# A change to a kernel

A Trainium2 kernel in Tile. Each change is traced through the code before it is run; then its result is given, and at the end why.

## The inputs

From the reference program:

~~~python
D_MODEL = 1024
BATCH = 1
SEQ = 256
DEPTH = 1
HEAD_DIM = 64
FOX_HEADS = 8
NSA_HEADS = 8
NSA_KV_GROUPS = 2
NSA_HPG = NSA_HEADS // NSA_KV_GROUPS
FOX_WIDTH = FOX_HEADS * HEAD_DIM
NSA_WIDTH = NSA_HEADS * HEAD_DIM
NSA_KV_WIDTH = NSA_KV_GROUPS * HEAD_DIM
CMP_BLOCK = 32
CMP_STRIDE = 16
SEL_BLOCK = 64
SEL_TOPN = 16
WINDOW = 512
FOX_Q_BLOCK = 128
NSA_Q_BLOCK = 64
REL_BUCKETS = 32
REL_MAX_DIST = 128
N_EXPERTS = 32
TOP_K = 4
D_EXPERT = D_MODEL
SWIGLU_LIMIT = 7.0
SWIGLU_ALPHA = 1.702
MOE_BLOCK = 256
RMS_EPS = 1e-6
NEG = -1e30
BIG = 1e9
IN_SIZES = (FOX_WIDTH, FOX_WIDTH, FOX_WIDTH, FOX_HEADS, NSA_WIDTH,
            NSA_KV_WIDTH, NSA_KV_WIDTH, NSA_KV_WIDTH, NSA_KV_WIDTH, NSA_KV_WIDTH, NSA_KV_WIDTH,
            3 * NSA_HEADS, D_MODEL, D_MODEL)
IN_WIDTH = sum(IN_SIZES)
kernel_name = "hybrid_fox_nsa_moe_block"
_drawn_inputs = setup_inputs
def setup_inputs(seed: int = 0) -> dict:
    key = jax.random.key(seed)
    ks = jax.random.split(key, 32)
    f32 = jnp.float32
    L, D, E, F = DEPTH, D_MODEL, N_EXPERTS, D_EXPERT
    def nrm(k, shape, s):
        return jax.random.normal(k, shape, f32) * s
    return {
        "x": nrm(ks[0], (BATCH, SEQ, D), 1.0),
        "c": nrm(ks[1], (BATCH, D), 1.0),
        "w_ada": nrm(ks[2], (L, D, 6 * D), 0.5 * D ** -0.5),
        "b_ada": nrm(ks[3], (L, 6 * D), 0.02),
        "g_mix_pre": 1.0 + nrm(ks[4], (L, D), 0.05),
        "g_mix_post": 1.0 + nrm(ks[5], (L, D), 0.05),
        "w_in": nrm(ks[6], (L, D, IN_WIDTH), D ** -0.5),
        "b_forget": jax.random.uniform(ks[7], (L, FOX_HEADS), f32, 3.0, 6.0),
        "pe_k": nrm(ks[8], (L, CMP_BLOCK, HEAD_DIM), 0.5),
        "pe_v": nrm(ks[9], (L, CMP_BLOCK, HEAD_DIM), 0.5),
        "w_cmp_k": nrm(ks[10], (L, CMP_BLOCK * HEAD_DIM, HEAD_DIM), (CMP_BLOCK * HEAD_DIM) ** -0.5),
        "w_cmp_v": nrm(ks[11], (L, CMP_BLOCK * HEAD_DIM, HEAD_DIM), (CMP_BLOCK * HEAD_DIM) ** -0.5),
        "w_fox_proj": nrm(ks[12], (L, FOX_WIDTH, D), FOX_WIDTH ** -0.5),
        "w_nsa_proj": nrm(ks[13], (L, NSA_WIDTH, D), NSA_WIDTH ** -0.5),
        "w_mix_out": nrm(ks[14], (L, D, D), D ** -0.5),
        "rel_bias": nrm(ks[15], (REL_BUCKETS, NSA_HEADS), 0.5),
        "g_ffn_pre": 1.0 + nrm(ks[16], (L, D), 0.05),
        "g_ffn_post": 1.0 + nrm(ks[17], (L, D), 0.05),
        "w_router": nrm(ks[18], (L, D, E), D ** -0.5),
        "b_router": nrm(ks[19], (L, E), 0.01),
        "w_gate": nrm(ks[20], (L, E, D, F), D ** -0.5),
        "b_gate": nrm(ks[21], (L, E, F), 0.01),
        "w_up": nrm(ks[22], (L, E, D, F), D ** -0.5),
        "b_up": nrm(ks[23], (L, E, F), 0.01),
        "w_down": nrm(ks[24], (L, E, F, D), F ** -0.5),
        "b_down": nrm(ks[25], (L, E, D), 0.01),
    }
def setup_inputs(seed=0):
    import zlib
    import numpy as np
    out = dict(_drawn_inputs(seed))
    spreads = {}
    factors = {'pe_k': 8.0,
     'g_ffn_post': 4.176,
     'b_router': 3.065,
     'b_gate': 8.0,
     'b_up': 8.0,
     'b_down': 8.0}
    for name, (base, spread) in spreads.items():
        noise = np.random.default_rng([zlib.crc32(name.encode()), seed]).standard_normal(out[name].shape)
        drawn = base * np.exp(spread * noise) if base else spread * noise
        out[name] = __import__('jax').numpy.asarray(drawn.astype(out[name].dtype))
    for name, factor in factors.items():
        out[name] = (out[name] * factor).astype(out[name].dtype)
    return out
~~~

## The kernel

This version passes the check below. Parts that the changes do not touch are left out, as marked.

~~~python
import math
from contextlib import ExitStack
import numpy as np
import concourse.bass as bass
import concourse.tile as tile
from concourse import mybir
from concourse._compat import with_exitstack
F32 = mybir.dt.float32
F32R = mybir.dt.float32r
BF = mybir.dt.bfloat16
I32 = mybir.dt.int32
U32 = mybir.dt.uint32
AF = mybir.ActivationFunctionType
OP = mybir.AluOpType
AX = mybir.AxisListType
ET = mybir.EngineType
S, D = 256, 1024
KT = D // 128
NE, TOPK = 32, 4
NBUCKET, MAXDIST = 32, 128
# ... lines 21 to 28 stand in the diff
def shape_constants():
    c = np.zeros((128, C_NP), np.float32)
    f = np.zeros((128, C_NF), np.float32)
    p = np.arange(128)
    c[:, C_ID:C_ID + 128] = np.eye(128)
    f[:, C_U:C_U + 128] = p[:, None] <= p[None, :]
    f[:, C_CM + 128:C_CM + 256] = np.where(p[None, :] <= p[:, None], 0.0, NEG)
    c[:, C_IOTA:C_IOTA + 128] = p[None, :] + 1
    f[:, C_BD:C_BD + 8] = (p[:, None] // 16) == np.arange(8)[None, :]
# ... lines 38 to 47 stand in the diff
    b = np.zeros((32, 768), np.float32)
    dist = 255 - np.arange(384)
    n = np.maximum(dist, 0)
    large = 16 + (np.log(np.maximum(n, 1).astype(np.float32) / np.float32(16.0))
                  / np.float32(math.log(MAXDIST / 16)) * np.float32(16.0)).astype(np.int32)
    bucket = np.where(n < 16, n, np.minimum(large, NBUCKET - 1))
    ok = dist >= 0
    b[bucket[ok], np.arange(384)[ok]] = 1.0
    b[:8, 384:] = np.where(ok, 0.0, NEG)[None, :]
    return np.concatenate([c, f], 1), b
@with_exitstack
def block_kernel(ctx: ExitStack, tc: tile.TileContext, consts_d, buck_d, params_d, relb_d, x_d, xT_d, wada_d, win1_d, win2_d, win3_d,
                 wc_d, wfox_d, wnsa_d, wmix_d, wr_d, bias_d, wg_d, wu_d, wd_d, out_d):
    nc = tc.nc
    PS = bass.MemoryType.PSUM
    pers = ctx.enter_context(tc.tile_pool(name="pers", bufs=1, side="left"))
    pz = ctx.enter_context(tc.tile_pool(name="two", bufs=1, side="left"))
    A_BUFS, B_BUFS, C_BUFS, SPLITS = 7, 5, 3, 3
    poolA = ctx.enter_context(tc.tile_pool(name="strA", bufs=A_BUFS, side="left"))
    ring = [(poolA, "wa")] * A_BUFS
    ring_pos = [0]
    def stream(src, cut=False):
        pool, tag = ring[ring_pos[0] % len(ring)]
        ring_pos[0] += 1
        t = pool.tile([128, 2048], F32, name=tag, tag=tag, **({"bufs": SPLITS} if tag == "sp" else {}))
        n, cols = src.shape[1], src.shape[2]
        v = t[:, :n * cols].rearrange("p (a b) -> p a b", a=n)
        if cut:
            nc.sync.dma_start(v[:, :n // 2, :], src[:, :n // 2, :])
            nc.sync.dma_start(v[:, n // 2:, :], src[:, n // 2:, :])
        else:
            nc.sync.dma_start(v, src)
        return v
    def tile_of(src, n):
        return src.rearrange("p (n c) -> p n c", n=n)
    frA = ctx.enter_context(ExitStack())
    fa = frA.enter_context(tc.tile_pool(name="frA", bufs=1, side="right"))
# ... lines 85 to 87 left out
    fb = frB.enter_context(tc.tile_pool(name="frB", bufs=1, side="right"))
# ... lines 89 to 92 left out
    cst = pers.tile([128, C_NP], F32, name="cst")
    nc.sync.dma_start(cst, consts_d[:, :C_NP])
    xt = pers.tile([128, 2, D], F32, name="xt")
    nc.sync.dma_start(xt, x_d.rearrange("(i p) d -> p i d", p=128))
    ident = cst[:, C_ID:C_ID + 128]
    iota1 = cst[:, C_IOTA:C_IOTA + 128]
# ... lines 99 to 132 left out
        for _ in range(3):
# ... lines 134 to 137 left out
        nc.scalar.activation(scr, src, AF.Square, accum_out=ss)
# ... lines 139 to 145 left out
        ps = ps_pj("cbp")
# ... lines 147 to 151 left out
    ss = pers.tile([128, 2, 2], F32, name="xss")
    for i in range(2):
        for h in range(2):
            square_sum(xt[:, i, h * 512:(h + 1) * 512], xn[i][:, h * 512:(h + 1) * 512], ss[:, i, h:h + 1])
    rx = [rsqrt(ss[:, i], f"xrs{i}") for i in range(2)]
    for i in range(2):
        nc.scalar.mul(xn[i], xt[:, i, :], rx[i])
    pb = ps_t("bps")
    nc.tensor.matmul(pb[:8, :384], relb, buck[:, :384], start=True, stop=True)
    rrev = fb.tile([8, 384], F32, name="rrev", tag="p0", bufs=2)
    nc.vector.tensor_tensor(rrev, pb[:8, :384], buck[:8, 384:], op=OP.add)
    scr = tc.dram_tile([8, 384], F32, name="scr")
    nc.scalar.dma_start(scr, rrev)
    adaT = pers.tile([128, 48], F32, name="adaT")
    def ada(v, qs=range(4)):
        for q in qs:
            for r in range(2):
                n = 8 * v + 2 * q + r
                w = ada_w[v, q][:, r, :]
                nc.vector.tensor_tensor_reduce(out=w, in0=w, in1=cb_, scale=1.0,
                                               scalar=par[:, P_BADA + n:P_BADA + n + 1], op0=OP.mult, op1=OP.add,
                                               accum_out=adaT[:, n:n + 1])
    SH1, SC1, GA1, SH2, SC2, GA2 = (adaT[:, 8 * i:8 * i + 8] for i in range(6))
    a1 = pers.tile([128, KT], F32, name="a1")
    BLK = ["fk", "fq", "fv", "mf0", "mf1", "mn0", "mn1"]
    blk_w = {}
    def load_blk(i):
        blk_w[BLK[i]] = [stream(tile_of(win3_d[2 * i + h], 4)) for h in range(2)]
    nc.sync.dma_start(cstF, consts_d[:, C_NP:])
# ... lines 181 to 188 stand in the diff
    hlo = pz.tile([128, KT, S], F32R, name="hlo", tag="hzl")
    def split(w, n, cols):
        t = pz.tile([128, 2, 1024], F32R, name="wsp", tag="sp", bufs=SPLITS)
        hi, lo = t[:, 0, :], t[:, 1, :]
        hv = hi[:, :n * cols].rearrange("p (a b) -> p a b", a=n)
        lv = lo[:, :n * cols].rearrange("p (a b) -> p a b", a=n)
        nc.scalar.copy(hv, w)
        nc.vector.tensor_tensor(lv, w, hv.bitcast(F32), op=OP.subtract)
        return hv, lv
    def mm_T(ps, q, hv, lv):
        for k2 in range(2):
            kt = 2 * q + k2
            for ct in range(4):
                o = ps[ct // 2][:, (ct % 2) * 256:(ct % 2 + 1) * 256]
                c = slice(ct * 128, (ct + 1) * 128)
                nc.tensor.matmul(o, hv[:, k2, c], hhi[:, kt, :], start=(kt == 0 and ct % 2 == 0), stop=False,
                                 skip_group_check=True)
                nc.tensor.matmul(o, hv[:, k2, c], hlo[:, kt, :], start=False, stop=False, skip_group_check=True)
                nc.tensor.matmul(o, lv[:, k2, c], hhi[:, kt, :], start=False, stop=(kt == KT - 1),
                                 skip_group_check=True)
    def mm_N(ps, q, hv, lv):
        cols = hv.shape[2]
        for k2 in range(2):
            kt = 2 * q + k2
            for i in range(2):
                t = slice(i * 128, (i + 1) * 128)
                nc.tensor.matmul(ps[i][:, :cols], hhi[:, kt, t], hv[:, k2, :], start=(kt == 0), stop=False)
                nc.tensor.matmul(ps[i][:, :cols], hlo[:, kt, t], hv[:, k2, :], start=False, stop=False)
                nc.tensor.matmul(ps[i][:, :cols], hhi[:, kt, t], lv[:, k2, :], start=False, stop=(kt == KT - 1))
# ... lines 218 to 220 left out
        ps = [ps_pj("pjT") for _ in range(2)]
# ... lines 222 to 226 left out
        ps = [ps_pj("pjN") for _ in range(2)]
# ... lines 228 to 233 left out
    for q in range(4):
# ... lines 235 to 244 left out
        for k2 in range(2):
            kt = 2 * q + k2
            src = pt[:, k2 * 256:(k2 + 1) * 256]
# ... lines 248 to 273 left out
    nc.scalar.activation(lf, lf, AF.Exp, scale=-1.0)
    gts = fb.tile([128, 2, 24], F32, name="gts")
    nc.scalar.activation(gts, zg, AF.Exp, scale=-1.0)
# ... lines 277 to 306 left out
    def ev_cmp(b, ps):
        if b == 0:
            for a, (dst, off) in enumerate(((xpk, P_PEK), (xpv, P_PEV))):
                for par_ in range(2):
                    for g in range(2):
                        src = ps[64 * g:64 * g + 64, a, :]
# ... lines 313 to 341 left out
        def f(b, ps):
            nc.scalar.mul(dst[:, 2 * b:2 * b + 2, :], ps, 0.125)
        return f
    def ev_copy(dst):
        def f(b, ps):
            nc.vector.tensor_copy(dst[:, 2 * b:2 * b + 2, :], ps)
# ... lines 348 to 369 left out
    nc.vector.tensor_reduce(mc, lc, axis=AX.X, op=OP.max)
    nc.vector.tensor_tensor(lc, lc, mc[:, :, None].to_broadcast([128, 16, 16]), op=OP.subtract)
    nc.scalar.activation(lc, lc, AF.Exp)
    nc.vector.tensor_reduce(mc, lc, axis=AX.X, op=OP.add)
# ... lines 374 to 415 left out
    def attend(L, v, ops, first, last):
# ... lines 417 to 420 left out
        p0 = fb.tile([128, 2, 256], F32, name="p0", tag="p0", bufs=2)
# ... lines 422 to 427 left out
        for g in range(2):
            nc.tensor.matmul(ops[64 * g:64 * g + 64, 0:256], v(g, 0), p0[:, g, :], start=first, stop=False,
                             skip_group_check=True)
        for g in range(2):
            nc.tensor.matmul(ops[64 * g:64 * g + 64, 128:256], v(g, 1), p1[:, g, :], start=False, stop=last,
                             skip_group_check=True)
# ... lines 434 to 436 left out
    def nsa_pair(j):
        ops = ps_o("nO")
        nc.tensor.matmul(ops[:, :S], vbd[:, 2 * j:2 * j + 2, :].rearrange("p g d -> p (g d)"), pcT, start=True, stop=False,
                         skip_group_check=True)
# ... lines 441 to 447 left out
    def fox_pair(j):
        def decay(sps):
            for g in range(2):
                h = 2 * j + g
                for i, o, n in ((1, 0, 256), (0, 256, 128)):
                    nc.tensor.matmul(sps[:, g, o:o + n], hsn[:, h:h + 1].to_broadcast([128, 128]), XC[:, 0:n],
                                     start=False, stop=False, skip_group_check=True)
                    nc.tensor.matmul(sps[:, g, o:o + n], XC[:, i * 128:(i + 1) * 128],
                                     hs[:, h:h + 1].to_broadcast([128, n]), start=False, stop=True,
                                     skip_group_check=True)
# ... lines 458 to 465 left out
        def f(b, ps):
            (nc.scalar.copy if b else nc.vector.tensor_copy)(mg[:, 4 * c + 2 * b:4 * c + 2 * b + 2, :], ps)
# ... lines 468 to 517 left out
    for half in range(2):
        for br, ws in (("f", w_fox), ("n", w_nsa)):
            ps = ps_s("oP")
            for a in range(2):
                hv, lv = split(ws[a][:, :, half * 512:(half + 1) * 512], 2, 512)
                for k2 in range(2):
                    j = 2 * a + k2
                    for ct in range(4):
                        o = ps[:, ct // 2, (ct % 2) * 256:(ct % 2 + 1) * 256]
                        c = slice(ct * 128, (ct + 1) * 128)
                        nc.tensor.matmul(o, hv[:, k2, c], y_hi[br][:, j, :], start=(j == 0 and ct % 2 == 0), stop=False,
                                         skip_group_check=True)
                        nc.tensor.matmul(o, hv[:, k2, c], y_lo[br][:, j, :], start=False, stop=False,
                                         skip_group_check=True)
                        nc.tensor.matmul(o, lv[:, k2, c], y_hi[br][:, j, :], start=False, stop=(j == 3),
                                         skip_group_check=True)
            for b in range(2):
                n0 = 4 * half + 2 * b
                src = ps[:, b, :].rearrange("p (a t) -> p a t", a=2)
# ... lines 537 to 558 left out
    def route(src, h, i, buf, acc):
# ... lines 560 to 563 left out
        for g in range(4):
            nc.tensor.matmul(acc[32 * g:32 * g + 32, i * 128:(i + 1) * 128], wr2[:, 4 * h + g, :],
                             buf[:, g * 128:(g + 1) * 128], start=(h == 0 and i == 0), stop=(h == 1),
                             skip_group_check=True, tile_position=(0, 32 * g))
# ... lines 568 to 588 left out
    fe = frE.enter_context(tc.tile_pool(name="frE", bufs=1, side="right", reuse_waits="tile"))
# ... lines 590 to 593 left out
    for h in range(2):
        parts = {}
        for a, i in [(0, 0), (0, 1), (1, 0), (1, 1), (2, 0), (3, 0), (2, 1), (3, 1)]:
# ... lines 597 to 599 left out
            with ExitStack() as order:
                if (a, i) == (2, 1):
                    order.enter_context(tc.issue_after(last.ins))
                for k2 in range(2):
# ... lines 604 to 607 left out
                    last = nc.tensor.matmul(mx[i][:, h, :], zhi[:, kt, t], lv[:, k2, :], start=False,
                                            stop=(kt == KT - 1))
        for i in range(2):
            square_sum(mx[i][:, h, :], ps_o("sq"), ss[:, i, h:h + 1])
            nc.vector.tensor_tensor(mgs[h][:, i, :], mx[i][:, h, :], G1[:, h * 512:(h + 1) * 512], op=OP.mult)
        for i in range(2):
            route(mgs[h][:, i, :], h, i, fe.tile([128, 512], F32, name="mTc", tag="mTc", bufs=2), prm)
    r1 = [rsqrt(ss[:, i], f"mrs{i}") for i in range(2)]
    prl = gather_groups(prm, fe, "rMp")
    ss2 = pers.tile([128, 2, 2], F32, name="yss")
    for i in range(2):
        for b in range(2):
            c = slice(b * 512, (b + 1) * 512)
            nc.vector.scalar_tensor_tensor(xt[:, i, c], mgs[b][:, i, :], r1[i], xt[:, i, c], op0=OP.mult, op1=OP.add)
            square_sum(xt[:, i, c], ps_pj("sq"), ss2[:, i, b:b + 1])
    for i in range(2):
        nc.vector.scalar_tensor_tensor(xlg[:, i, :], prl[:, i * 32:i * 32 + 32], r1[i], xlg[:, i, :], op0=OP.mult,
                                       op1=OP.add)
    r2 = [rsqrt(ss2[:, i], f"yrs{i}") for i in range(2)]
    lg = pers.tile([128, 2, 32], F32, name="lg")
    for i in range(2):
        nc.vector.scalar_tensor_tensor(lg[:, i, :], xlg[:, i, :], r2[i], rcb, op0=OP.mult, op1=OP.add)
    v8 = pers.tile([128, 2, 8], F32, name="v8")
    i8 = pers.tile([128, 2, 8], U32, name="i8")
    for i in range(2):
        nc.vector.max(v8[:, i, :], lg[:, i, :])
# ... lines 634 to 640 stand in the diff
        nc.vector.tensor_tensor(oh[:, i], cst[:, C_IOTA:C_IOTA + 32][:, :, None].to_broadcast([128, 32, 4]),
# ... lines 642 to 648 stand in the diff
    nc.tensor.matmul(pq[:, 0:32], ub[:, 0, :], Mb[:, 0, :], start=True, stop=True)
    nc.tensor.matmul(pq[:, 32:64], ub[:, 1, :], Mb[:, 0, :], start=True, stop=False)
    nc.tensor.matmul(pq[:, 32:64], ub[:, 0, :], Mb[:, 1, :], start=False, stop=True)
    nc.tensor.matmul(pq[:, 64:96], ub[:, 1, :], Mb[:, 0, :], start=True, stop=False)
    nc.tensor.matmul(pq[:, 64:96], ub[:, 1, :], Mb[:, 1, :], start=False, stop=True)
    pos = pers.tile([128, 2, 32], F32, name="pos")
    nc.vector.tensor_tensor(pos, pq[:, :64].rearrange("p (i e) -> p i e", i=2), M, op=OP.mult)
    cnt = pers.tile([1, 32], I32, name="cnt")
    nc.vector.tensor_copy(cnt, pq[0:1, 64:96])
    cmaxf = pers.tile([1, 1], F32, name="cmaxf")
    nc.vector.tensor_reduce(cmaxf, pq[0:1, 64:96], axis=AX.X, op=OP.max)
    cmax = pers.tile([1, 1], I32, name="cmax")
# ... lines 661 to 664 left out
    ring[:] = ([(poolB, "wb")] * 3 + [(poolA, "wa")] * 5 + [(poolC, "wc")] * C_BUFS + [(poolA, "wa")] * 2
               + [(poolB, "wb")] * 2 + [(pz, "sp")] * SPLITS)
    ring_pos[0] = 0
    mo = ctx.enter_context(tc.tile_pool(name="moe", bufs=1, side="right", reuse_waits="tile"))
    pm = ctx.enter_context(tc.tile_pool(name="psM", bufs=1, space=PS))
    res = {}
    def new_yacc():
        res["y"] = pz.tile([128, 2, D], F32, name="yacc", tag="hzh")
        nc.gpsimd.memset(res["y"], 0.0)
    def ps_w(name="pw"):
        return pm.tile([128, 512], F32, name=name, tag="pw", bufs=4)
    def ps_x(name="px"):
        return pm.tile([128, 512], F32, name=name, tag="px", bufs=2)
# ... lines 678 to 693 stand in the diff
                else:
                    dve = nc.vector.tensor_scalar(xg[:, kt, :], src, a2[:, kt:kt + 1], SH2[:, kt:kt + 1], op0=OP.mult,
                                                  op1=OP.add)
        return pe, act_, dve
    def glu(gps, act):
        n = act.shape[1]
        nc.vector.tensor_scalar(act, gps, LIMIT, None, op0=OP.min)
        sgm = mo.tile([128, 512], F32, name="sgm", tag="sgm")[:, :n]
        nc.scalar.activation(sgm, act, AF.Sigmoid, scale=ALPHA)
        nc.vector.tensor_tensor(act, act, sgm, op=OP.mult)
    def lift(ups, act):
        nc.vector.tensor_scalar(ups, ups, -LIMIT, LIMIT, op0=OP.max, op1=OP.min)
        nc.vector.scalar_tensor_tensor(act, ups, 1.0, act, op0=OP.add, op1=OP.mult)
    def weigh(dps, wsl, hi, lo):
        nc.scalar.activation(hi, dps, AF.Copy, scale=wsl)
        nc.vector.scalar_tensor_tensor(lo, dps, wsl, hi.bitcast(F32), op0=OP.mult, op1=OP.subtract)
    def add_slots(ps, ys, st, i, h, start, stop):
        for n in range(2):
            nc.tensor.matmul(ps, st[:, i * 128:(i + 1) * 128], ys[n][:, h * 512:(h + 1) * 512],
                             start=(start and n == 0), stop=(stop and n == 1))
    def combine(ys, st):
        for i in range(2):
            for h in range(2):
                cps = ps_c("cc")
# ... lines 718 to 781 stand in the diff
        return [stream(rows_src(w[e], 2 * a, 2), cut=w is wd_d and e == NE - 1 and a == 3) for a in range(4)]
    first = [stream(rows_src(wg_d[0], 2 * a, 2)) for a in (2, 3)]
    ahead = {}
    for w, e in ((wu_d, 0), (wg_d, 1), (wu_d, 1), (wd_d, 0)):
        ahead[w.name, e] = load_w(w, e)
    two = []
    for a, tag in enumerate(("hzh", "hzl")):
        t = pz.tile([128, 2, D], F32, name="w" + tag, tag=tag)
# ... lines 790 to 889 stand in the diff
        with tc.If(nc.values_load(cmax, min_val=0, max_val=S) > 128, preferred_fallthrough_block=False):
# ... lines 891 to 904 stand in the diff
    nc.scalar.activation(s4, e4, AF.Sigmoid, scale=-1.0)
    nc.scalar.activation(e4, e4, AF.Sigmoid)
    nc.vector.reciprocal(s4, s4)
    nc.vector.tensor_tensor(e4, e4, s4, op=OP.mult)
    den = pers.tile([128, 2], F32, name="den")
# ... lines 910 to 934 stand in the diff
            load_ada(5, (q,))
            ada(5, (q,))
# ... lines 937 to 943 stand in the diff
                    nc.tensor.transpose(pt[:, k * 128:(k + 1) * 128],
# ... lines 945 to 973 stand in the diff
            nc.vector.tensor_tensor(yg[i][:, c], total[i, h], G2[:, c], op=OP.mult)
    r = [rsqrt(ss[:, i], f"ors{i}") for i in range(2)]
    for i in range(2):
        for h in range(2):
            c = slice(h * 512, (h + 1) * 512)
            nc.vector.scalar_tensor_tensor(xt[:, i, c], yg[i][:, c], r[i], xt[:, i, c], op0=OP.mult, op1=OP.add)
            nc.sync.dma_start(out_d[i * 128:(i + 1) * 128, c], xt[:, i, c])
def kernel(**inputs):
    import concourse.bacc as _bacc
    from concourse.bass_utils import run_bass_kernel_spmd as _run
    a = {k: np.asarray(v) for k, v in inputs.items()}
    f = lambda n: np.ascontiguousarray(a[n][0])
    col = lambda v: np.ascontiguousarray(v.reshape(-1, 128).T)
    rep = lambda v: np.broadcast_to(v.reshape(1, -1), (128, v.size))
    def pe(v):
        w = v.reshape(16, 2, 64).transpose(2, 1, 0).reshape(64, 32)
        return np.concatenate([w, w], 0)
    c, b = shape_constants()
    params = np.concatenate([col(a["c"][0]), col(a["b_ada"][0]), col(a["g_mix_pre"][0]), col(a["g_mix_post"][0]),
                             col(a["g_ffn_pre"][0]), col(a["g_ffn_post"][0]), pe(a["pe_k"][0]), pe(a["pe_v"][0]),
# ... lines 994 to 998 left out
    nq = cut("nq", 512).reshape(D, 2, 4, 64).transpose(0, 2, 1, 3).reshape(D, 512)
    w_in = np.concatenate([cut("vsl", 128), cut("vwn", 128), cut("ff", 8), cut("ng", 24),
# ... lines 1001 to 1003 left out
    def tiles(v, k, cols):
        v = v.reshape(*v.shape[:-2], v.shape[-2] // (128 * k), k, 128, v.shape[-1] // cols, cols)
        v = np.moveaxis(v, (-5, -2, -3, -4, -1), (-5, -4, -3, -2, -1))
        return v.reshape(*v.shape[:-2], k * cols)
    w_ada = tiles(a["w_ada"][0].T, 2, D)[:, 0]
    w_in3 = tiles(w_in[:, 1312:], 4, 512).transpose(1, 0, 2, 3).reshape(14, 128, 2048)
    experts = lambda n: tiles(a[n][0], 2, D)[:, :, 0]
    mats = lambda v: tiles(v, 2, D)[:, 0]
    arrays = {
        "consts": c, "bucket_consts": b, "params": params, "rel_bias": a["rel_bias"],
        "x": a["x"][0], "xT": tiles(a["x"][0].T, KT, S)[0, 0], "w_ada": w_ada,
        "w_in1": tiles(w_in[:, :800], 2, 800)[:, 0], "w_in2": tiles(w_in[:, 800:1312], 2, 512)[:, 0], "w_in3": w_in3, "w_cmp": np.concatenate([cmpw("w_cmp_k"), cmpw("w_cmp_v")], 1),
        "w_fox_proj": mats(a["w_fox_proj"][0]),
# ... lines 1017 to 1023 stand in the diff
    feed, args = {}, []
    for n, v in arrays.items():
        v = np.ascontiguousarray(v)
        feed[f"in_{n}_dram"] = v
        args.append(nc.dram_tensor(f"in_{n}_dram", v.shape, mybir.dt.from_np(v.dtype), kind="ExternalInput").ap())
    args.append(nc.dram_tensor("out_0_dram", (S, D), F32, kind="ExternalOutput").ap())
    with tile.TileContext(nc) as tc:
        block_kernel(tc, *args)
    r = _run(nc, [feed], core_ids=[0])
    return r.results[0]["out_0_dram"].reshape(1, S, D)
~~~

## The check

Each version is built for the chip and then run in the instruction-level simulator with its race detector on. The run must end, and the outputs must be finite and agree with the reference within bounds. A version can fail by a data race, a semaphore race, a deadlock, NaN or inf, wrong values, a read of memory that it has not written, or a refusal by the build. The simulator fills memory that was never written with NaN and refuses most reads of bytes that still belong to an earlier tile. Tile gives a tile its slot at its first write; tiles of one tag take their slots in the order in which the code first writes them, while other ready work may be reordered; a deadlock over slots is found when the kernel is built.

## Change 1, to the kernel above

~~~diff
--- before.py
+++ after.py
@@ -21,8 +21,8 @@
 NEG = -1e30
 EPS = 1e-6
 LIMIT, ALPHA = 7.0, 1.702
-CH = 64
-C_ID, C_IOTA, C_SLOT, C_ES, C_QM, C_NP = 0, 128, 256, 259, 291, 297
+SL = 32
+C_ID, C_IOTA, C_SLOT, C_ES, C_NP = 0, 128, 256, 259, 291
 C_U, C_CM, C_BD, C_RV, C_HS, C_FL, C_NF = 0, 128, 384, 392, 394, 402, 530
 P_C, P_BADA, P_GPRE, P_GPOST, P_GFPRE, P_GFPOST, P_PEK, P_PEV, P_BF, P_BR, P_N = (
     0, 8, 56, 64, 72, 80, 88, 120, 152, 160, 192)
@@ -38,10 +38,8 @@
     f[:, C_RV] = p >= 31
     f[:, C_RV + 1] = 1.0
     c[:, C_SLOT] = p % 32 + 1
-    c[:, C_SLOT + 1] = p % 64 + 1
+    c[:, C_SLOT + 1] = np.where(p < 128 - SL, p + SL + 1, -1)
     c[:, C_SLOT + 2] = p + 1
-    c[:, C_QM:C_QM + 4] = (p[:, None] // 32) == np.arange(4)[None, :]
-    c[:, C_QM + 4:C_QM + 6] = (p[:, None] // 64) == np.arange(2)[None, :]
     f[:, C_HS:C_HS + 8] = ((p[:, None] % 32) == np.arange(8)[None, :]) & (p[:, None] < 96)
     c[:, C_ES:C_ES + 32] = (p[:, None] % 32) == np.arange(32)[None, :]
     f[:, C_FL:C_FL + 128] = np.eye(128)[::-1]
@@ -181,8 +179,17 @@
     btr = stream(bass.AP(tensor=scr.tensor, offset=scr.offset, ap=[[1, 128], [384, 8], [1, 256]]))
     wc = stream(wc_d.rearrange("p (r d) -> p r d", r=32))
     wck, wcv = wc[:, 0:16, :], wc[:, 16:32, :]
-    biasf = pers.tile([96, D], F32, name="biasf")
-    nc.sync.dma_start(biasf, bias_d)
+    bb = pers.tile([96, 3, D], BF, name="bb")
+    es3 = pers.tile([96, 32], BF, name="es3")
+    nc.gpsimd.tensor_copy(es3, cst[:96, C_ES:C_ES + 32])
+    bsrc = [stream(tile_of(bias_d[:, 0:2 * D], 2)), stream(tile_of(bias_d[:, 2 * D:], 1))]
+    for m in range(3):
+        bs = bsrc[m // 2][:96, m % 2, :]
+        nc.gpsimd.tensor_copy(bb[:, m, :], bs)
+        for g in (1, 2, 2):
+            r = slice(32 * g, 32 * g + 32)
+            nc.gpsimd.tensor_tensor(bs[r, :], bs[r, :], bb[r, m, :], op=OP.subtract)
+            nc.gpsimd.tensor_copy(bb[r, m, :], bs[r, :])
     wr = fa.tile([128, KT, 32], F32, name="wr")
     nc.sync.dma_start(wr, wr_d.rearrange("p (k e) -> p k e", k=KT))
     hhi = pz.tile([128, KT, S], F32R, name="hhi", tag="hzh")
@@ -634,7 +641,7 @@
         nc.vector.max_index(i8[:, i, :], v8[:, i, :], lg[:, i, :])
     f8 = pers.tile([128, 2, 8], F32, name="f8")
     nc.vector.tensor_scalar(f8, i8, 1.0, None, op0=OP.add)
-    oh = fa.tile([128, 2, 32, 4], F32, name="oh")
+    oh = fe.tile([128, 2, 32, 4], F32, name="oh")
     M = pers.tile([128, 2, 32], F32, name="M")
     Mb = pers.tile([128, 2, 32], BF, name="Mb")
     for i in range(2):
@@ -642,7 +649,7 @@
                                 f8[:, i, None, 0:4].to_broadcast([128, 32, 4]), op=OP.is_equal)
     nc.vector.tensor_reduce(M, oh, axis=AX.X, op=OP.add)
     nc.vector.tensor_copy(Mb, M)
-    ub = fa.tile([128, 2, 128], BF, name="ub")
+    ub = fe.tile([128, 2, 128], BF, name="ub")
     nc.vector.tensor_copy(ub[:, 0, :], ucum)
     nc.vector.tensor_copy(ub[:, 1, :], ones)
     pq = ps_t("pq")
@@ -678,16 +685,17 @@
     def ps_c(name="pcc"):
         return pm.tile([128, 512], F32, name=name, tag="pcc", bufs=2)
     def gather(ohs, xg):
+        n = ohs.shape[2]
         for b in range(2):
             ps = ps_x("gx")
             for k in range(4):
                 kt = 4 * b + k
                 for i in range(2):
-                    pe = nc.tensor.matmul(ps[:, k * 128:(k + 1) * 128], xt[:, i, kt * 128:(kt + 1) * 128], ohs[:, i],
+                    pe = nc.tensor.matmul(ps[:, k * n:(k + 1) * n], xt[:, i, kt * 128:(kt + 1) * 128], ohs[:, i],
                                           start=(i == 0), stop=(i == 1))
             for k in range(4):
                 kt = 4 * b + k
-                src = ps[:, k * 128:(k + 1) * 128]
+                src = ps[:, k * n:(k + 1) * n]
                 if k % 2:
                     act_ = nc.scalar.activation(xg[:, kt, :], src, AF.Identity, bias=SH2[:, kt:kt + 1],
                                                 scale=a2[:, kt:kt + 1])
@@ -718,64 +726,57 @@
                 add_slots(cps, ys, st, i, h, True, True)
                 dst = res["y"][:, i, h * 512:(h + 1) * 512]
                 nc.vector.tensor_tensor(dst, cps, dst, op=OP.add)
-    def slot_rows(e, st, shift, col):
+    def slots(st, e, n, col, shift):
         pb_ = ps_x("pb")
-        nc.tensor.matmul(pb_[:, :S], esel[:, e:e + 1].to_broadcast([32, 128]), posT, start=True, stop=True)
-        nc.vector.tensor_scalar(st, pb_[:, :S], -float(shift), cst[:, C_SLOT + col:C_SLOT + col + 1], op0=OP.add,
-                                op1=OP.is_equal)
-    def onehot(e, c, reps):
-        oh1 = mo.tile([128, 2, 128], F32, name="oh1", tag="oh1")
-        w = 128 // reps
+        k = 128 // n
+        for d in range(n):
+            nc.tensor.matmul(pb_[d * k:(d + 1) * k, :], es3[:, e + d:e + d + 1].to_broadcast([96, k]), rw, start=True,
+                             stop=True, skip_group_check=True, tile_position=(0, d * k))
+        src = pb_[:, 0:S]
+        ids = cst[:, C_SLOT + col:C_SLOT + col + 1]
+        if shift:
+            nc.vector.tensor_scalar(st, src, -float(shift), ids, op0=OP.add, op1=OP.is_equal)
+        else:
+            nc.vector.tensor_scalar(st, src, ids, None, op0=OP.is_equal)
+        wsl = mo.tile([128, 1], F32, name="wsl", tag="wsl", bufs=3)
+        wst = mo.tile([128, S], F32, name="wst", tag="sgm")
+        nc.vector.tensor_tensor_reduce(out=wst, in0=st.bitcast(F32), in1=pb_[:, S:2 * S], scale=1.0, scalar=0.0,
+                                       op0=OP.mult, op1=OP.add, accum_out=wsl)
+        return wsl
+    def onehot(oh, e, first, n):
         for i in range(2):
             src = pos[:, i, e:e + 1]
-            if c:
+            if first:
                 pc_ = mo.tile([128, 1], F32, name="posc", tag="posc", bufs=2)
-                nc.vector.tensor_scalar(pc_, src, -128.0 * c, None, op0=OP.add)
+                nc.vector.tensor_scalar(pc_, src, -float(first), None, op0=OP.add)
                 src = pc_
-            nc.vector.tensor_scalar(oh1[:, i, :].rearrange("p (a s) -> p a s", a=reps),
-                                    iota1[:, None, :w].to_broadcast([128, reps, w]), src, r2[i], op0=OP.is_equal,
-                                    op1=OP.mult)
-        return oh1
-    def slot_weights(e, c, reps):
-        oh1 = onehot(e, c, reps)
-        wsl = mo.tile([128, 4], F32, name="wsl", tag="wsl", bufs=2)
-        pw_ = ps_x("pwsl")
-        for i in range(2):
-            nc.tensor.matmul(pw_[:, 0:1], oh1[:, i], W[:, i, e:e + 1], start=(i == 0), stop=(i == 1))
-        if reps == 1:
-            nc.vector.tensor_copy(wsl[:, 0:1], pw_[:, 0:1])
-        else:
-            q = C_QM if reps == 4 else C_QM + 4
-            nc.vector.tensor_scalar(wsl[:, 0:reps], cst[:, q:q + reps], pw_[:, 0:1], None, op0=OP.mult)
-        return wsl
+            nc.vector.tensor_scalar(oh[:, i, :], iota1[:, :n], src, r2[i], op0=OP.is_equal, op1=OP.mult)
     def turn(act, aT):
         n = act.shape[1]
         pt = ps_x("aTp")
         for b in range(n // 128):
             nc.tensor.transpose(pt[:, b * 128:(b + 1) * 128], act[:, b * 128:(b + 1) * 128], ident)
         nc.scalar.copy(aT[:, 0:n], pt[:, 0:n])
-    def products(ps, e, m, lhs, w, reps):
-        M, N = 128 // reps, min(512, D // reps)
-        for r in range(reps):
-            k = slice(32 * m, 32 * m + 32)
-            nc.tensor.matmul(ps[r * M:(r + 1) * M, :N], cst[k, C_ES + e:C_ES + e + 1].to_broadcast([32, M]),
-                             biasf[k, r * N:(r + 1) * N], start=True, stop=False, skip_group_check=True,
-                             tile_position=(32 * m, r * M))
+    Q = D // 4
+    def products(ps, e, m, lhs, w):
+        for r in range(4):
+            nc.tensor.matmul(ps[r * SL:(r + 1) * SL, :Q], es3[:, e:e + 1].to_broadcast([96, SL]),
+                             bb[:, m, r * Q:(r + 1) * Q], start=True, stop=False, skip_group_check=True,
+                             tile_position=(0, r * SL))
         for kt in range(KT):
-            for r in range(reps):
-                nc.tensor.matmul(ps[r * M:(r + 1) * M, :N], lhs(kt), w[kt // 2][:, kt % 2, r * N:(r + 1) * N],
-                                 start=False, stop=(kt == KT - 1), skip_group_check=True, tile_position=(0, r * M))
+            for r in range(4):
+                nc.tensor.matmul(ps[r * SL:(r + 1) * SL, :Q], lhs(kt), w[kt // 2][:, kt % 2, r * Q:(r + 1) * Q],
+                                 start=False, stop=(kt == KT - 1), skip_group_check=True, tile_position=(0, r * SL))
     def products_128(ps, e, m, lhs, w):
-        k = slice(32 * m, 32 * m + 32)
         for h in range(2):
-            nc.tensor.matmul(ps[h], cst[k, C_ES + e:C_ES + e + 1].to_broadcast([32, 128]),
-                             biasf[k, h * 512:(h + 1) * 512], start=True, stop=False)
+            nc.tensor.matmul(ps[h], es3[:, e:e + 1].to_broadcast([96, 128]), bb[:, m, h * 512:(h + 1) * 512],
+                             start=True, stop=False)
         for kt in range(KT):
-            rows = w(kt) if callable(w) else w[kt // 2][:, kt % 2, :]
+            rows = w(kt)
             for h in range(2):
                 nc.tensor.matmul(ps[h], lhs(kt), rows[:, h * 512:(h + 1) * 512], start=False, stop=(kt == KT - 1))
     engs = [ET.PE, ET.Activation, ET.DVE]
-    xg, rv, act, ysst = {}, {}, {}, {}
+    xg, rv, act, wts = {}, {}, {}, {}
     def load_w(w, e):
         if (w.name, e) in ahead:
             return ahead.pop((w.name, e))
@@ -790,100 +791,84 @@
         nc.sync.dma_start(t, rows_src(wg_d[0], 2 * a, 2))
         two.append(t)
     ahead[wg_d.name, 0] = two + first
-    def by_count(e, few, many):
-        with tc.If(rv[e] > CH, preferred_fallthrough_block=False) as cmp:
-            many()
-        with cmp.Else():
-            with tc.If(rv[e] > 32, preferred_fallthrough_block=False) as cmp2:
-                few(2)
-            with cmp2.Else():
-                few(4)
-    def gather_pair(e):
-        o2 = mo.tile([128, 2, 2, CH], F32, name="oh2", tag="oh2")
-        for i in range(2):
-            for d in range(2):
-                nc.vector.tensor_scalar(o2[:, i, d], iota1[:, :CH], pos[:, i, e + d:e + d + 1], r2[i], op0=OP.is_equal,
-                                        op1=OP.mult)
-        x2 = mo.tile([128, KT, 2, CH], F32, name="xg2", tag="xg", bufs=2)
-        last = gather(o2.rearrange("p i d s -> p i (d s)"), x2.rearrange("p k e s -> p k (e s)"))
+    def gather4(e):
+        o4 = mo.tile([128, 2, 128], F32, name="oh1", tag="oh1")
+        for d in range(4):
+            onehot(o4[:, :, d * SL:(d + 1) * SL], e + d, 0, SL)
+        x4 = mo.tile([128, KT, 128], F32, name="xg4", tag="xg")
+        last = gather(o4, x4)
         with ExitStack() as order:
             for ins in last:
                 order.enter_context(tc.issue_after(ins.ins))
-            for d in range(2):
-                xg[e + d] = x2[:, :, d, :]
+            for d in range(4):
+                xg[e + d] = x4[:, :, d * SL:(d + 1) * SL]
                 rv[e + d] = nc.values_load(cnt[0:1, e + d:e + d + 1], engines=engs)
     def big(name):
         return mo.tile([128, D], F32, name=name, tag="big")
-    def gate_full(ps, w, e, c, x1, a):
-        gather(onehot(e, c, 1), x1)
-        products_128(ps, e, 0, lambda kt: x1[:, kt, :], w)
-        for h in range(2):
-            glu(ps[h], a[:, h * 512:(h + 1) * 512])
-    def up_full(ps, w, e, x1, a):
-        products_128(ps, e, 1, lambda kt: x1[:, kt, :], w)
-        for h in range(2):
-            lift(ps[h], a[:, h * 512:(h + 1) * 512])
-    def turn_full(a, aT):
-        for h in range(2):
-            turn(a[:, h * 512:(h + 1) * 512], aT[:, h * 512:(h + 1) * 512])
-    def down_full(dps, w, e, c, aT, ys, st):
-        products_128(dps, e, 2, lambda kt: aT[:, kt * 128:(kt + 1) * 128], w)
-        wsl = slot_weights(e, c, 1)
-        slot_rows(e, st, 128 * c, 2)
-        for h in range(2):
-            weigh(dps[h], wsl[:, 0:1], ys[0][:, h * 512:(h + 1) * 512], ys[1][:, h * 512:(h + 1) * 512])
-    def new_ps():
-        return [ps_w() for _ in range(2)]
-    def new_act():
-        return mo.tile([128, D], F32, name="act", tag="act", bufs=2)
     def new_ys():
         t = pz.tile([128, 2, D], F32R, name="ys", tag="hzl")
-        return [t[:, n, :] for n in range(2)], mo.tile([128, S], F32R, name="st", tag="st")
-    def new_x1():
-        return big("xg1").rearrange("p (k s) -> p k s", k=KT)
-    def expert_gate(e):
-        w, ps = load_w(wg_d, e), new_ps()
-        act[e], x1 = new_act(), new_x1()
-        xg[e] = xg[e], x1
-        def few(reps):
-            n = D // reps
-            products(ps[0], e, 0, lambda kt: xg[e][0][:, kt, 0:128 // reps], w, reps)
-            glu(ps[0][:, :n], act[e][:, 0:n])
-        by_count(e, few, lambda: gate_full(ps, w, e, 0, x1, act[e]))
-    def expert_up(e, before):
-        w, ps = load_w(wu_d, e), new_ps()
-        def few(reps):
-            before()
-            n = D // reps
-            products(ps[0], e, 1, lambda kt: xg[e][0][:, kt, 0:128 // reps], w, reps)
-            lift(ps[0][:, :n], act[e][:, 0:n])
-        def many():
-            before()
-            up_full(ps, w, e, xg[e][1], act[e])
-        by_count(e, few, many)
-    def expert_down(e, w):
-        ys, st = ysst[e] = new_ys()
-        aT, dps = big("aT"), new_ps()
-        def few(reps):
-            n = D // reps
-            turn(act[e][:, 0:n], aT[:, 0:n])
-            av = aT[:, 0:n].rearrange("p (b r s) -> p b r s", b=n // 128, r=reps)
-            products(dps[0], e, 2, lambda kt: av[:, kt % (n // 128), kt // (n // 128), :], w, reps)
-            wsl = slot_weights(e, 0, reps)
-            slot_rows(e, st, 0, 0 if reps == 4 else 1)
-            s = mo.tile([128, 512], F32, name="s", tag="sgm")[:, :n]
-            nc.scalar.copy(s, dps[0][:, :n])
-            for r in range(reps):
-                c = slice(r * n, (r + 1) * n)
-                weigh(s, wsl[:, r:r + 1], ys[0][:, c], ys[1][:, c])
-        def many():
-            turn_full(act[e], aT)
-            down_full(dps, w, e, 0, aT, ys, st)
-        by_count(e, few, many)
+        return [t[:, n, :] for n in range(2)]
+    def new_st():
+        return mo.tile([128, S], F32R, name="st", tag="st", bufs=2)
+    def rest(e, f):
+        with tc.If(rv[e] > SL, preferred_fallthrough_block=False):
+            f(1)
+            with tc.If(rv[e] > 2 * SL, preferred_fallthrough_block=False):
+                f(2)
+                with tc.If(rv[e] > 3 * SL, preferred_fallthrough_block=False):
+                    f(3)
+    def gate(e, x, w, a):
+        ps = ps_w()
+        products(ps, e, 0, lambda kt: x[:, kt, :], w)
+        glu(ps[:, :Q], a)
+    def up(e, x, w, a):
+        ps = ps_w()
+        products(ps, e, 1, lambda kt: x[:, kt, :], w)
+        lift(ps[:, :Q], a)
+    def down(e, a, w, y, p0):
+        aT = mo.tile([128, Q], F32, name="aT", tag="aT", bufs=2)
+        turn(a, aT)
+        av = aT.rearrange("p (b r s) -> p b r s", b=2, r=4)
+        ps = ps_w()
+        products(ps, e, 2, lambda kt: av[:, kt % 2, kt // 2, :], w)
+        for r in range(4):
+            (nc.scalar.copy if r % 2 else nc.vector.tensor_copy)(y[p0:p0 + SL, r * Q:(r + 1) * Q],
+                                                                 ps[r * SL:(r + 1) * SL, :Q])
+    def split_slots(y, wsl):
+        ys = new_ys()
+        for h in range(2):
+            c = slice(h * 512, (h + 1) * 512)
+            weigh(y[:, c], wsl, ys[0][:, c], ys[1][:, c])
+        return ys
+    def rest_front(e, wg, wu):
+        a3 = mo.tile([128, 3, Q], F32, name="act3", tag="act3")
+        xr = mo.tile([128, KT, 96], F32, name="xr", tag="big")
+        def f(c):
+            if c == 1:
+                o3 = mo.tile([128, 2, 96], F32, name="oh3", tag="oh1")
+                onehot(o3, e, SL, 96)
+                gather(o3, xr)
+            x, a = xr[:, :, (c - 1) * SL:c * SL], a3[:, c - 1, :]
+            gate(e, x, wg, a)
+            up(e, x, wu, a)
+        rest(e, f)
+        return a3
+    def rest_back(e, a3, wd):
+        with tc.If(rv[e] > SL, preferred_fallthrough_block=False):
+            y = big("y3")
+            nc.vector.memset(y, 0.0)
+            st = new_st()
+            wsl = slots(st, e, 1, 1, 0)
+            down(e, a3[:, 0, :], wd, y, 0)
+            with tc.If(rv[e] > 2 * SL, preferred_fallthrough_block=False):
+                down(e, a3[:, 1, :], wd, y, SL)
+                with tc.If(rv[e] > 3 * SL, preferred_fallthrough_block=False):
+                    down(e, a3[:, 2, :], wd, y, 2 * SL)
+            combine(split_slots(y, wsl), st)
     def overflow():
         def rows_of(w, e):
             def f(kt):
-                t = mo.tile([128, D], F32, name="wrow", tag="xg", bufs=2)
+                t = mo.tile([128, D], F32, name="wrow", tag="xg")
                 nc.sync.dma_start(t, w[e][kt // 2][:, kt % 2 * D:(kt % 2 + 1) * D])
                 return t
             return f
@@ -891,14 +876,31 @@
             for e in range(NE):
                 r_e = nc.values_load(cnt[0:1, e:e + 1], min_val=0, max_val=S)
                 with tc.If(r_e > 128, preferred_fallthrough_block=False):
-                    x1, a, aT = new_x1(), pz.tile([128, 2, D], F32, name="acto", tag="hzl")[:, 0, :], big("aT")
-                    gate_full(new_ps(), rows_of(wg_d, e), e, 1, x1, a)
-                    up_full(new_ps(), rows_of(wu_d, e), e, x1, a)
-                    turn_full(a, aT)
-                    ys, st = new_ys()
-                    down_full(new_ps(), rows_of(wd_d, e), e, 1, aT, ys, st)
+                    o1 = mo.tile([128, 2, 128], F32, name="oh1", tag="oh1")
+                    onehot(o1, e, 128, 128)
+                    x1 = big("xg1").rearrange("p (k s) -> p k s", k=KT)
+                    a = pz.tile([128, 2, D], F32, name="acto", tag="hzl")[:, 0, :]
+                    gather(o1, x1)
+                    ps = [ps_w() for _ in range(2)]
+                    products_128(ps, e, 0, lambda kt: x1[:, kt, :], rows_of(wg_d, e))
+                    for h in range(2):
+                        glu(ps[h], a[:, h * 512:(h + 1) * 512])
+                    ps = [ps_w() for _ in range(2)]
+                    products_128(ps, e, 1, lambda kt: x1[:, kt, :], rows_of(wu_d, e))
+                    for h in range(2):
+                        lift(ps[h], a[:, h * 512:(h + 1) * 512])
+                    aT = big("aT")
+                    for h in range(2):
+                        turn(a[:, h * 512:(h + 1) * 512], aT[:, h * 512:(h + 1) * 512])
+                    ps = [ps_w() for _ in range(2)]
+                    products_128(ps, e, 2, lambda kt: aT[:, kt * 128:(kt + 1) * 128], rows_of(wd_d, e))
+                    st = new_st()
+                    wsl = slots(st, e, 1, 2, 128)
+                    ys = new_ys()
+                    for h in range(2):
+                        weigh(ps[h], wsl, ys[0][:, h * 512:(h + 1) * 512], ys[1][:, h * 512:(h + 1) * 512])
                     combine(ys, st)
-    gather_pair(0)
+    gather4(0)
     e4 = pers.tile([128, 2, 4], F32, name="e4")
     s4 = pers.tile([128, 2, 4], F32, name="s4")
     nc.vector.tensor_tensor(e4, v8[:, :, 0:4], v8[:, :, 0:1].to_broadcast([128, 2, 4]), op=OP.subtract)
@@ -910,25 +912,31 @@
     nc.vector.tensor_reduce(den, e4, axis=AX.X, op=OP.add)
     nc.vector.reciprocal(den, den)
     nc.vector.tensor_tensor(e4, e4, den[:, :, None].to_broadcast([128, 2, 4]), op=OP.mult)
-    W = pers.tile([128, 2, 32], F32, name="W")
+    W = mo.tile([128, 2, 3, 32], F32, name="W", tag="act3")
     oh = mo.tile([128, 2, 32, 4], F32, name="ohW", tag="oh1")
     for i in range(2):
         nc.vector.tensor_tensor(oh[:, i], cst[:, C_IOTA:C_IOTA + 32][:, :, None].to_broadcast([128, 32, 4]),
                                 f8[:, i, None, 0:4].to_broadcast([128, 32, 4]), op=OP.is_equal)
         nc.vector.tensor_tensor(oh[:, i], oh[:, i], e4[:, i, None, :].to_broadcast([128, 32, 4]), op=OP.mult)
-    nc.vector.tensor_reduce(W, oh, axis=AX.X, op=OP.add)
-    r2i = pers.tile([128, 2], F32, name="r2i")
-    for i in range(2):
-        nc.vector.reciprocal(r2i[:, i:i + 1], r2[i])
-        nc.vector.tensor_scalar(W[:, i, :], W[:, i, :], r2i[:, i:i + 1], None, op0=OP.mult)
+    nc.vector.tensor_reduce(W[:, :, 0, :], oh, axis=AX.X, op=OP.add)
+    for g in (1, 2):
+        nc.vector.tensor_copy(W[:, :, g, :], W[:, :, 0, :])
     pqt = ps_x("pqT")
     for i in range(2):
         nc.tensor.transpose(pqt[:32, i * 128:(i + 1) * 128], pos[:, i, :], ident)
-    esel = pers.tile([32, 32], BF, name="esel")
-    nc.vector.tensor_copy(esel, cst[:32, C_ES:C_ES + 32])
-    posT = pers.tile([32, S], BF, name="posT")
-    nc.vector.tensor_copy(posT, pqt[:32, :S])
+        nc.tensor.transpose(pqt[:96, S + i * 128:S + (i + 1) * 128], W[:, i, :, :].rearrange("p g e -> p (g e)"), ident)
+    rw = mo.tile([96, 2 * S], BF, name="rw")
+    nc.gpsimd.memset(rw, 0.0)
+    nc.vector.tensor_copy(rw[:32, 0:S], pqt[:32, 0:S])
+    wT = mo.tile([96, S], F32, name="wT", tag="sgm")
+    nc.vector.tensor_copy(wT, pqt[:96, S:2 * S])
+    nc.vector.tensor_copy(rw[:, S:2 * S], wT)
+    for g in (1, 2, 2):
+        r = slice(32 * g, 32 * g + 32)
+        nc.vector.tensor_tensor(wT[r, :], wT[r, :], rw[r, S:2 * S], op=OP.subtract)
+        nc.vector.tensor_copy(rw[r, S:2 * S], wT[r, :])
     gp2 = pers.tile([128, KT], F32, name="gp2")
+    done, wu = None, {}
     for e in range(NE + 1):
         if NE - 10 < e < NE - 1 and e % 2 == 0:
             q = (e - NE + 8) // 2
@@ -937,7 +945,7 @@
         if e == NE - 1:
             nc.vector.tensor_tensor(gp2, GA2, par[:, P_GFPOST:P_GFPOST + 8], op=OP.mult)
         if e == NE:
-            G2 = mo.tile([128, D], F32, name="G2", tag="act", bufs=2)
+            G2 = big("G2")
             for b in range(2):
                 pt = ps_x("gT2")
                 for k in range(4):
@@ -945,29 +953,46 @@
                                         gp2[:, 4 * b + k:4 * b + k + 1].to_broadcast([128, 128]), ident)
                 nc.scalar.copy(G2[:, b * 512:(b + 1) * 512], pt)
         if e < NE:
-            expert_gate(e)
+            wg = load_w(wg_d, e)
+            a = mo.tile([128, Q], F32, name="act", tag="act", bufs=2)
+            gate(e, xg[e], wg, a)
             if e == 0:
                 new_yacc()
-            if e % 2 == 1 and e + 1 < NE:
-                gather_pair(e + 1)
-            expert_up(e, (lambda: combine(*ysst[e - 2])) if e > 1 else (lambda: None))
+            if done is not None:
+                combine(*done)
+                done = None
+            wu = load_w(wu_d, e)
+            up(e, xg[e], wu, a)
+            if e % 4 == 3 and e + 1 < NE:
+                gather4(e + 1)
+            act[e] = a
         if e:
             w = load_w(wd_d, e - 1)
             if e == NE - 1:
                 ahead[wd_d.name, e] = load_w(wd_d, e)
                 overflow()
-            if e == NE:
-                total = {(i, h): (ps_w if h else ps_c)("tot") for i in range(2) for h in range(2)}
-                for (i, h), ps in total.items():
-                    nc.tensor.matmul(ps, ident, res["y"][:, i, h * 512:(h + 1) * 512], start=True, stop=False)
-                    add_slots(ps, *ysst[NE - 2], i, h, False, False)
-            expert_down(e - 1, w)
+            p = e - 1
+            if p % 4 == 0:
+                y4 = mo.tile([128, D], F32, name="y4", tag="y4")
+            if p % 4 == 1:
+                st4 = new_st()
+                wsl4 = slots(st4, p - 1, 4, 0, 0)
+            down(p, act[p], w, y4, SL * (p % 4))
+            rest_back(p, act3, w)
+            if p % 4 == 3 and p < NE - 1:
+                done = split_slots(y4, wsl4), st4
+        if e < NE:
+            act3 = rest_front(e, wg, wu)
+    total = {(i, h): (ps_w if h else ps_c)("tot") for i in range(2) for h in range(2)}
     for (i, h), ps in total.items():
-        add_slots(ps, *ysst[NE - 1], i, h, False, True)
+        nc.tensor.matmul(ps, ident, res["y"][:, i, h * 512:(h + 1) * 512], start=True, stop=False)
+    ys = split_slots(y4, wsl4)
+    for (i, h), ps in sorted(total.items(), key=lambda x: x[0][1]):
+        add_slots(ps, ys, st4, i, h, False, True)
     ss = pers.tile([128, 2, 2], F32, name="oss")
-    yg = [mo.tile([128, D], F32, name="yg0", tag="big"), mo.tile([128, D], F32, name="yg1", tag="act", bufs=2)]
-    for i in range(2):
-        sq = mo.tile([128, D], F32, name="osq", tag="xg", bufs=2)
+    yg = [poolA.tile([128, D], F32, name="yg", tag="wa") for i in range(2)]
+    for i in range(2):
+        sq = poolA.tile([128, D], F32, name="osq", tag="wa")
         for h in range(2):
             c = slice(h * 512, (h + 1) * 512)
             square_sum(total[i, h], sq[:, c], ss[:, i, h:h + 1])
@@ -1017,7 +1042,7 @@
         "w_nsa_proj": mats(a["w_nsa_proj"][0].reshape(2, 4, 64, D).transpose(1, 0, 2, 3).reshape(512, D)),
         "w_mix_out": mats(a["w_mix_out"][0]),
         "w_router": a["w_router"][0].reshape(KT, 128, NE).transpose(1, 0, 2).reshape(128, KT * NE),
-        "biases": np.concatenate([a["b_gate"][0], a["b_up"][0], a["b_down"][0]], 0),
+        "biases": np.tile(np.concatenate([a["b_gate"][0], a["b_up"][0], a["b_down"][0]], 1), (4, 1)),
         "w_gate": experts("w_gate"), "w_up": experts("w_up"), "w_down": experts("w_down"),
     }
     nc = _bacc.Bacc("TRN2", target_bir_lowering=False, num_devices=1)
~~~

### Trace

1. The hunks in order.
- Constants: `CH` becomes `SL = 32`. `C_SLOT+1` becomes p+33 for p < 96 and -1 above. `C_QM` goes.
- Biases: `biasf` becomes `bb` (bf16, [96,3,D]), filled through two `stream` tiles on GpSimd, and `es3`, copied from `cst` on GpSimd.
- `oh`, `ub`: moved from pool `fa` to `fe`.
- `gather`: a width `n` replaces 128.
- `slots`, `onehot`, `products`, `products_128`: rewritten; PSUM tags "px" and "pw", mo tags "wsl" (3), "sgm", "st" (2).
- Expert helpers: four experts share a gather of 32 slots each, and the remaining slots go through `rest_front` and `rest_back` under `tc.If`; mo tags "oh1", "xg", "big", "aT", "act3", "y4".
- `overflow`: inlined. W, `rw`, `wT`: new weight rows.
- Main loop: reordered. `G2` moves from tag "act" with two buffers to `big("G2")`. `yg` and `osq` move to `poolA`, tag "wa".
- Host: `biases` becomes [128, 3072].

2. Bias split. `np.tile(np.concatenate([...], 1), (4, 1))` gives [128, 3072], so `bias_d[:, 0:2 * D]` fills 2048 columns of one stream tile and the rest 1024 of another. For `g in (1, 2, 2)`, rows 32-63 end as b - bf16(b) rounded. Rows 64-95 have two subtractions and end as the second residual. `es3` has a one at p%32 == e in all three groups, so the K=96 product adds the three parts. The `tensor_tensor` operands share start partitions, and GpSimd touches SBUF only. The values are right.

3. Is every byte of `rw` written before `slots` reads it? `nc.gpsimd.memset(rw, 0.0)` covers all 96 rows. Positions then go into rows 0-31 of columns 0-255, and the W parts into columns 256-511. W repeats three times, so the transpose puts the same weight in rows e, 32+e and 64+e, and the three bf16 parts sum back to it. Positions up to 256 are exact in bf16. The removal of `r2i` matches: the weight no longer passes through a one-hot scaled by `r2`.

4. Slot numbering. For n=4, row 32d+s matches position s+1 of expert e+d. For the remaining slots, row p matches p+33, and `onehot(o3, e, SL, 96)` compares pos-32 with 1..96. For overflow, pos-128 compares with p+1. The -1 rows match nothing, since an unselected token has 0. These agree.

5. `products`: r=0 writes partitions 0-31 and r=3 writes 96-127 of one bank, columns 0-255. Each quadrant has its own `start=True`. The Trainium skill's PSUM page makes the zero region one bank by the quadrants written, so the four groups do not clear each other. All matmuls start at row 0, so none sits at another row position.

6. `turn` on [128,256]: column b*128+32r+s of aT holds feature 256r+128b+q, which is block kt=2r+b. `av[:, kt % 2, kt // 2, :]` selects exactly that. `down` copies quadrant r to rows p0..p0+31, columns 256r onward; p0 is 0, 32, 64 or 96. After p%4 == 3 all of `y4` is written.

7. Tags "st" (2) and "wsl" (3): `st4` and `wsl4` live from p%4 == 1 to the combine or split. Meanwhile three `rest_back` blocks each take one and drop it. Does the third collide? Slots come from a free pool, so each block takes a free slot, and its predecessor's is free again. At most two of either are alive.

8. Tag "hzh" at e=0: `new_yacc()` follows `gate(0, ...)`, yet `rest_front(0, wg, wu)` reads `wg[0]`, the "hzh" tile of `two`, later. Must the memset wait for that? Yes, until the conditional block ends. Nothing in that block reads `res["y"]`; its first user is a combine in `rest_back(0)` at e=1. The memset alone is on GpSimd, so other ready work can go past it. There is no cycle in the data. Whether the builder lets the conditional pass the pending memset is not shown, so this remains a possible stall only.

9. Stream ring: 18 slots. In trip e, wg(e), wu(e) and wd(e-1) are alive, 12 tiles; at e=31 wd(31) makes 16. Four extra ada tiles arrive one per even trip from 24 to 30. It fits. `yg` and `osq` take four of the seven "wa" slots after the last weights.

10. Tag "big". `mo` is opened with `bufs=1`, and `big` passes no count, so there is one slot. Its users are `xr`, `y3`, `xg1`, the overflow `aT`, and now `G2`. First trips: at e=0 `xr` is written and read within `rest_front`. At e=1 `y3` is written in `rest_back(0)`, read by `split_slots` within the same block, and released before the next `xr`. Middle trips repeat that. At e=31, `overflow` uses `x1` for gate and up, then `aT` once `x1` is finished with. All of these are short-lived.

11. Last trip, e=NE=32. `G2 = big("G2")` comes first, and `nc.scalar.copy(G2[:, b * 512:(b + 1) * 512], pt)` writes it. Later in the same trip p=31, and `rest_back(p, act3, w)` runs: inside its `tc.If` it does `y = big("y3")` and `nc.vector.memset(y, 0.0)`. That block is built whatever the count is at run time. So `y3` needs the only "big" slot, and `G2` was written earlier in code order.

12. When is `G2` released? Its readers are at the end: `nc.vector.tensor_tensor(yg[i][:, c], total[i, h], G2[:, c], op=OP.mult)`. `total` starts from `nc.tensor.matmul(ps, ident, res["y"][...], start=True, stop=False)`. `res["y"]` is updated by `combine(split_slots(y, wsl), st)` inside `rest_back(31)`, after the memset of `y3`. So `y3` waits for G2's release, that release waits for `yg`, `yg` for `total`, `total` for `res["y"]`, and `res["y"]` for the block that holds `y3`. The chain closes.

13. Can reordering break it? Tiles of one tag are first written in code order, so `y3` cannot go ahead of `G2`. The old code kept `G2` in "act" with `bufs=2`; the new line takes the slot away from the last `rest_back`. No printed line frees `G2` earlier.

14. Remaining places. `wst` and `sgm` share "sgm" and are each consumed locally. PSUM tags take 4+2+2 banks, and `total` uses two "pw" and two "pcc" with none held. SBUF totals cannot be formed, because pools are left out.

15. Weighing: the cycle on the single "big" slot between `G2` and the last `y3` follows on every schedule and would be met while slots are assigned at build. The "hzh" order in step 8 is only possible, and of the same kind. The forecast is a deadlock found by the build.

Verdict before the run: it deadlocks (chance of passing: 4 in 100).

### Result

The version deadlocked.

~~~text
DeadlockException: Deadlock detected!
Tile st_22094 (needed by I-21910, BassTileConditionalBlock from kernel.py::875) is waiting for a slot of tag 'st' (without tag= or offset=, a tile's tag is its name) of pool 'moe' (bufs=2); only 1 of that tag's slots is held (by st_21276), but this control-flow block can't start until as many are free as its body uses.
If the tiles on a line above must be live at the same time, raise bufs= for their tag or give some of them another tag.
  line 1055, in kernel: with tile.TileContext(nc) as tc:
~~~

## Trying a fix

The message names a conditional block at line 875, the outer `tc.If` of `overflow()`: the hunk there starts at 876 with `for e in range(NE):`. Its unrolled body writes many `st` tiles and so uses both slots of tag 'st'. `overflow()` is built at e=31, while `st4`, written at p=29 (the held `st_21276`), must live until p=31. Only one slot is free, so the block never starts. Moving the held tile across this block set it off. `wsl4` is held likewise while the body rotates through three "wsl" slots. Raising `bufs` may only raise what the body takes, so the body needs tags with nothing held: "oh1" and "posc" are idle and fit. Steps 10 to 13 found a further cycle, on "big" between `G2` and the last `y3`; `G2` goes to "wa".

~~~diff
--- before.py
+++ after.py
@@ -739,5 +739,6 @@
         else:
             nc.vector.tensor_scalar(st, src, ids, None, op0=OP.is_equal)
-        wsl = mo.tile([128, 1], F32, name="wsl", tag="wsl", bufs=3)
+        tag, bufs = ("posc", 2) if shift else ("wsl", 3)
+        wsl = mo.tile([128, 1], F32, name="wsl", tag=tag, bufs=bufs)
         wst = mo.tile([128, S], F32, name="wst", tag="sgm")
         nc.vector.tensor_tensor_reduce(out=wst, in0=st.bitcast(F32), in1=pb_[:, S:2 * S], scale=1.0, scalar=0.0,
@@ -895,5 +896,5 @@
                     ps = [ps_w() for _ in range(2)]
                     products_128(ps, e, 2, lambda kt: aT[:, kt * 128:(kt + 1) * 128], rows_of(wd_d, e))
-                    st = new_st()
+                    st = mo.tile([128, S], F32R, name="st", tag="oh1")
                     wsl = slots(st, e, 1, 2, 128)
                     ys = new_ys()
@@ -946,5 +947,5 @@
             nc.vector.tensor_tensor(gp2, GA2, par[:, P_GFPOST:P_GFPOST + 8], op=OP.mult)
         if e == NE:
-            G2 = big("G2")
+            G2 = poolA.tile([128, D], F32, name="G2", tag="wa")
             for b in range(2):
                 pt = ps_x("gT2")
~~~

No tile held at e=31 now shares a tag with the overflow body. `o1` is read before `st` needs the "oh1" slot, and `posc` before `wsl`. No slot grows, since the sizes match. `G2` with two `yg` and two `osq` takes five of seven "wa" slots, and wd(31) at most four before them. A third holding across a block, or a fault in left-out lines, remains the risk; passing is more likely than not. Chance of passing: 77 in 100.

The patched version passed the check.

The run confirms that the patched version builds and agrees with the reference; it was not run on a chip. The patch cures the fault for the check. The "wsl" and `G2` edits were not tested alone, so neither is proven necessary. The printed lines show no further place to mend.

## Why change 1 failed

The deciding rule comes from the message: for the tiles made inside it, a conditional block needs its whole body's slots free at entry. `st4` cannot give its slot up first. It is released after the last `add_slots(ps, ys, st4, i, h, False, True)`, whose `total` is seeded from `res["y"]`, and the waiting block updates `res["y"]` through `combine`. Before the change, `ysst[29]` was combined in `expert_up` at e=31, ahead of `overflow()`, and `ysst[30]` came after it.

On a chip. The build stops while the instructions are being ordered, so no program exists and nothing reaches a chip.

The trace in hindsight. Right outcome, wrong cause: the trace rested on `G2` and `y3` in tag "big", while the message names `st`.

Step 7 is false as a count of what has to be free: "At most two of either are alive" weighed only the `rest_back` blocks. The `overflow` block wants 2 `st` slots while `st4` holds one, 3 against 2. For `wsl` the same count, which no message confirms, is 3 plus 1, 4 against 3.

Step 15 made the `G2` cycle the decisive one, yet the `st` wait stands at e=31, a trip before `G2` is written at e=32.

The `G2` cycle in steps 11 to 13 has no false number found, but was not run alone; the patched version does not have it. Step 8's "hzh" doubt is settled as harmless for the build: the patched version keeps those lines and passes. Step 14 left the SBUF totals open; the patched version fits.

To carry over. When a tile held across a conditional block shares a tag with tiles made inside it, count how many slots the whole block's body uses, loops included, against those free at its entry, for every block crossed.
